# A change to a kernel

A Trainium2 kernel in Tile. Each change is traced through the code before it is run; then its result is given, and at the end why.

## The inputs

From the reference program:

~~~python
D_MODEL = 1024
BATCH = 1
SEQ = 2048
DEPTH = 1
DEC_BATCH = 8
DEC_SEQ = 16
PAST_LEN = 2048
CHUNK = 64
D_A = 1024
D_B = 1024
GMLP_CHUNK = 128
A_GROUPS = 8
A_GROUP_DIM = D_A // A_GROUPS
CONV_WIDTH = 31
CONV_HIST = CONV_WIDTH - 1
EPS = 1e-6
SPLITS = (D_A, 2 * D_A, 3 * D_A, 3 * D_A + D_B, 3 * D_A + 2 * D_B, 3 * D_A + 3 * D_B, 3 * D_A + 3 * D_B + D_MODEL)
IN_COLS = 3 * D_A + 3 * D_B + 2 * D_MODEL
kernel_name = 'streaming_gmlp_conformer_hybrid'
_first_inputs = setup_inputs
_narrow_inputs = setup_inputs
~~~

The reference program's inputs, by name, type and shape:

~~~text
x_prompt: float32 [1, 2048, 1024]
x_sample: float32 [8, 16, 1024]
state_conv: float32 [1, 8, 30, 1024]
c_prompt: float32 [1, 1024]
c_sample: float32 [8, 1024]
w_ada: float32 [1, 1024, 3072]
b_ada: float32 [1, 3072]
norm_g: float32 [1, 1024]
w_in: float32 [1, 1024, 8192]
b_in: float32 [1, 8192]
ln_v_g: float32 [1, 1024]
ln_v_b: float32 [1, 1024]
w_spatial: float32 [1, 8, 128, 128]
b_spatial: float32 [1, 8, 128]
conv_w: float32 [1, 31, 1024]
conv_b: float32 [1, 1024]
ln_c_g: float32 [1, 1024]
ln_c_b: float32 [1, 1024]
w_o_a: float32 [1, 1024, 1024]
w_o_b: float32 [1, 1024, 1024]
w_out: float32 [1, 1024, 1024]
final_g: float32 [1024]
~~~

## The kernel

This version passes the check below. Parts that the changes do not touch are left out, as marked.

~~~python
import heapq
from contextlib import ExitStack
import concourse.bass as bass
import concourse.tile as tile
from concourse import mybir
from concourse._compat import with_exitstack
from concourse.masks import make_identity
F32 = mybir.dt.float32
F32R = mybir.dt.float32r
AF = mybir.ActivationFunctionType
ALU = mybir.AluOpType
PSUM = bass.MemoryType.PSUM
P = 128
D = 1024
KC = D // P
NS = 8
LS = 16
SAMPLE = NS * LS
SEQ = 2048
TAPS = 31
HIST = TAPS - 1
# ... lines 22 to 27 stand in the diff
ADA = [(-3, False, False), (-0.5, True, True), (0.5, False, True), (1.5, False, False)]
XD = -6
# ... lines 30 to 38 stand in the diff
GROUPS = [(0, 768, 0), (0, 768, 768), (SAMPLE, 512, 1536)]
VC = 256
class Val:
    def __init__(self, plan, tag, shape, dt, name):
        self.plan, self.tag, self.shape, self.dt, self.name = plan, tag, shape, dt, name
        self.t = None
        self.uses = 0
        self.free_at = 0.0
        self.parts = {}
    def __getitem__(self, key):
        return self.t[key]
    def part(self, key):
        if key not in self.parts:
            self.parts[key] = Part(self)
        return self.parts[key]
# ... lines 54 to 58 left out
class Op:
    __slots__ = ("eng", "cost", "fn", "vals", "due", "nb", "step", "func", "n_deps", "users",
                 "ready", "seq", "lat")
class Plan:
# ... lines 63 to 77 left out
    def op(self, eng, cost, fn, reads=(), writes=(), due=0.0, nb=-1, step=None, func=None,
           commute=False, lat=0.0):
        o = Op()
        o.eng, o.cost, o.fn, o.due, o.nb, o.step, o.func = eng, cost, fn, due, nb, step, func
        o.lat = lat
        o.users, o.ready, o.seq = [], 0.0, len(self.ops)
        deps = set()
        vals = set()
        for x in reads:
            p = x if isinstance(x, Part) else x.part(None)
            vals.add(p.val)
            deps.update(p.writers)
            p.readers.append(o)
        for x in writes:
            p = x if isinstance(x, Part) else x.part(None)
            vals.add(p.val)
            if commute and p.commuting and not p.readers:
                p.writers.append(o)
                continue
            deps.update(p.readers)
            deps.update(p.writers)
            p.writers, p.readers, p.commuting = [o], [], commute
        deps.discard(o)
        for d in deps:
            d.users.append(o)
        o.n_deps = len(deps)
        o.vals = list(vals)
        for v in vals:
            v.uses += 1
        self.ops.append(o)
        return o
    def run(self):
# ... lines 110 to 122 left out
        at = 0
# ... lines 124 to 207 left out
def c_dve(n):
    return n / 960.0 + 0.13
def c_dve2(n):
    return n / 1920.0 + 0.13
def c_act(n, fixed=0.15):
    return n / 1200.0 + fixed
# ... lines 214 to 216 left out
def encoder_kernel(ctx: ExitStack, tc: tile.TileContext, xT, hist0, cT, w_ada, w_cols, w_v,
# ... lines 218 to 228 left out
    stp = ctx.enter_context(tc.tile_pool(name="st", bufs=2, space=PSUM))
# ... lines 230 to 242 left out
    def kd(shape, name):
        v = plan.val(None, shape, F32, name)
        v.t = drp.tile(shape, F32, name=name)
        v.uses = 1 << 30
        return v
    uid = [0]
    def slot(name, dt=F32):
        uid[0] += 1
        return plan.val("u", [P, UW], dt, f"{name}_{uid[0]}")
# ... lines 252 to 268 left out
    vec = kv([P, 15 * 8 + 24], "vec")
# ... lines 270 to 276 left out
    V_NORM, V_BIN, V_LVG, V_LVB, V_CB, V_LCG, V_LCB, V_FG, V_ADA = 0, 8, 72, 80, 88, 96, 104, 112, 120
    def col(base, j):
        return vec.t[:, base + j:base + j + 1]
    def dma(out_fn, in_ap, writes, nbytes, due=0.0, nb=-1, reads=(), extra=0.0):
        return op("sp", nbytes / 340e3 + extra, lambda: nc.sync.dma_start(out=out_fn(), in_=in_ap),
                  writes=writes, reads=reads, due=due, nb=nb, lat=2.0)
# ... lines 283 to 285 left out
    step_no = [0]
    def new_step():
        step_no[0] += 1
        return step_no[0]
    dma(lambda: cin.t, cT, [cin], 36 * 1024, due=-9)
    dma(lambda: vec.t, vecs, [vec], 64 * 1024, due=-9)
    op("dve", 0.15, lambda: nc.vector.tensor_scalar(
        vec.t[:, V_ADA + 8:V_ADA + 16], vec.t[:, V_ADA + 8:V_ADA + 16], 1.0, None, op0=ALU.add),
       reads=[vec], writes=[vec], due=-9)
    op("pool", 0.5, lambda: make_identity(nc, ident.t), writes=[ident])
    op("dve", 0.1, lambda: nc.vector.tensor_tensor(fold.t, ident.t[:, :9], ident.t[:, 9:18], op=ALU.add),
       reads=[ident], writes=[fold], due=-9)
    op("pool", 0.3, lambda: nc.gpsimd.memset(ones.t, 1.0), writes=[ones])
    op("act", 0.3, lambda: nc.scalar.activation(ones_r.t, ones.t, AF.Copy), reads=[ones], writes=[ones_r],
       due=-6)
    op("pool", 0.2, lambda: nc.gpsimd.memset(half.t, -0.5), writes=[half])
    op("act", 0.3, lambda: nc.scalar.activation(cin.t, cin.t, AF.Silu), reads=[cin], writes=[cin],
       due=-9, func="silu")
    op("dve", 0.2, lambda: nc.vector.tensor_copy(cr.t[:, :, :9], cin.t), reads=[cin], writes=[cr], due=-9)
    op("dve", 0.2, lambda: nc.vector.tensor_tensor(
        cr.t[:, :, 9:], cin.t, cr.t[:, :, :9].bitcast(F32), op=ALU.subtract), reads=[cin, cr], writes=[cr], due=-9)
    def unit(name):
        uid[0] += 1
        return plan.val("ws", [P, D], F32R, f"{name}{uid[0]}")
    def raw(name):
        uid[0] += 1
        return plan.val("wr", [P, D], F32, f"{name}{uid[0]}")
# ... lines 313 to 321 stand in the diff
        def view(v):
            return v.t[:, :n].rearrange("p (a b) -> p a b", a=shape[0])
        dma(lambda: view(wr), src, [wr], n * P * 4, due=due - 2)
        halved(wr, lambda: wr.t[:, :n], wh, lambda: wh.t[:, :n], wl, lambda: wl.t[:, :n], n, due - 0.8)
        return wh, wl, view
    HB = D // 2
    kept = {}
    def weight_pair(wi, gi, due):
        us = [unit(f"w{i}") for i in range(7)]
        if wi in kept:
            store_ = kept[wi]
            for i, u in enumerate(us):
                op("sp", D * 512 / 340e3, lambda i=i, u=u: nc.sync.dma_start(
                    out=u.t.bitcast(F32), in_=store_.t[:, i, :]), reads=[store_.part(i)], writes=[u],
                   due=due - 2.5 + 0.25 * i, lat=2.0)
            return us
        r1, r2, ss = raw("ra"), raw("rb"), raw("rs")
        for r, i in ((r1, wi), (r2, wi + 1)):
            dma(lambda r=r: r.t, w_cols[i], [r], D * 512, due=due - 3)
        def tt(o, oh, a, ah, b, bh, sign, d):
            op("dve", c_dve(HB), lambda: nc.vector.tensor_tensor(
                o.t[:, oh * HB:oh * HB + HB], a.t[:, ah * HB:ah * HB + HB], b.t[:, bh * HB:bh * HB + HB],
                op=ALU.add if sign > 0 else ALU.subtract), reads=[a, b], writes=[o], due=d)
        d = due - 1.3
        halved(r1, lambda: r1.t, us[0], lambda: us[0].t, us[1], lambda: us[1].t, D, d)
        tt(ss, 1, r2, 0, r2, 1, 1, d)
        tt(ss, 0, ss, 1, r1, 0, -1, d + 0.1)
        halved(ss, lambda: ss.t, us[2], lambda: us[2].t, us[3], lambda: us[3].t, D, d + 0.3)
        tt(r2, 0, r1, 0, r2, 0, -1, d + 0.4)
# ... lines 351 to 361 stand in the diff
        for i, u in enumerate(us):
            op("sp", D * 512 / 340e3, lambda i=i, u=u: nc.sync.dma_start(
                out=store_.t[:, i, :], in_=u.t.bitcast(F32)), reads=[u], writes=[store_.part(i)],
               due=due + 0.25 * i, lat=2.0)
        return us
    AW = 256
    def ada(name, q, at, due, whole):
        ps = bank(f"ada{name}{q}")
# ... lines 370 to 376 stand in the diff
                        nc.tensor.matmul(ps.t[:9, :AW], cin.t[:, k, :], w.t[:, z * AW:(z + 1) * AW],
                                         start=(k == 0), stop=(k == KC - 1))
                op("pe", len(ks) * 0.43, mm4, reads=[w, cin], writes=[ps], due=due)
                continue
            wh, wl = slot("wah", F32R), slot("wal", F32R)
            op("act", c_act(m, 0.1), lambda w=w, wh=wh, m=m: nc.scalar.activation(
                wh.t[:, :m], w.t[:, :m], AF.Copy), reads=[w], writes=[wh], due=due)
            op("dve", c_dve(m), lambda w=w, wh=wh, wl=wl, m=m: nc.vector.tensor_tensor(
                wl.t[:, :m], w.t[:, :m], wh.t[:, :m].bitcast(F32), op=ALU.subtract),
               reads=[w, wh], writes=[wl], due=due)
            def mm(wh=wh, wl=wl, ks=ks):
                for z, k in enumerate(ks):
                    for i, x in enumerate((wh, wl)):
                        nc.tensor.matmul(ps.t[:18, :AW], cr.t[:, k, :], x.t[:, z * AW:(z + 1) * AW],
                                         start=(k == 0 and i == 0), stop=(k == KC - 1 and i == 1))
            op("pe", len(ks) * 0.22, mm, reads=[wh, wl, cr], writes=[ps], due=due)
        a = slot("ada")
        rows = 9 if whole else 18
        op("act", 0.35, lambda: nc.scalar.activation(a.t[:rows, :AW], ps.t[:rows, :AW], AF.Copy),
           reads=[ps], writes=[a], due=due)
        def tr():
            for i in range(2):
                nc.tensor.matmul(ps.t[:, AW + 9 * i:AW + 9 * i + 9], a.t[:rows, i * P:(i + 1) * P], fold.t[:rows, :],
# ... lines 400 to 421 left out
    def rstd(ps, nt, due, name, scale=1.0 / D):
# ... lines 423 to 430 left out
    def over_partitions(hi, lo, cuts, due, name, scale=1.0):
# ... lines 432 to 442 left out
    def spread(r, nt, cuts, due, name, direct=False):
# ... lines 444 to 468 left out
    def both(v):
        return [v.part(0), v.part(1)]
    def split(src, n, due, name):
        hi, lo = slot(f"{name}h", F32R), slot(f"{name}l", F32R)
# ... lines 473 to 478 left out
    def product(wi, acts, cuts, name):
        st = new_step()
        wh, wl, _ = weight(w_cols[wi].rearrange("p (k c) -> p k c", k=KC), (KC, P), st, name)
        ps = pair(name)
        state = {"n": 0}
        for k in range(KC):
            hi, lo = acts[k][:2]
            reads = acts[k][2] if len(acts[k]) > 2 else [hi, lo]
            def mm(k=k, hi=hi, lo=lo):
                first, last = state["n"] == 0, state["n"] == KC - 1
                state["n"] += 1
                ks = slice(k * P, (k + 1) * P)
                for i, (a, b) in enumerate(((wh, hi), (wh, lo), (wl, hi))):
                    for z, (c0, cw_) in enumerate(cuts):
                        nc.tensor.matmul(ps.t[:, z, :cw_], a.t[:, ks], b.t[:, c0:c0 + cw_],
                                         start=first and i == 0, stop=last and i == 2)
            op("pe", 3 * len(cuts) * c_mm(cuts[0][1]), mm, reads=[wh, wl, *reads], writes=[ps], due=st + k * 0.1,
               step=st, commute=True)
        return ps, st
    def p2(v, nh):
        return v.t[:, :2 * nh].rearrange("p (a b) -> p a b", a=2)
    def halves(n):
        return [(0, n // 2), (n // 2, n // 2)]
    def strassen(wi, bias, gi, hx, n, name, func=None, table=None, off=0):
        nh = n // 2
        st = new_step()
        st2 = new_step()
        x1h, x1l, x2h, x2l, x3h, x3l, x4 = weight_pair(wi, gi, st)
# ... lines 507 to 511 left out
        def prod(wn, xn, acc, part, first, step, due):
            wh, wl, ho, lo_ = W[wn]
            xs = [hx[xn, k] for k in range(4)]
            def mm():
                for k in range(4):
                    hi, lo, xo, _ = xs[k]
# ... lines 518 to 526 left out
        def snap(i, z, due, f=AF.Identity, t=None):
            op("act", c_act(nh, 0.28), lambda: nc.scalar.activation(half(i, z), B(), f, bias=col(bias, i)),
               reads=[bk, vec], writes=[out[i].part(z)], due=due, func=t)
# ... lines 530 to 537 left out
        op("dve", c_dve(nh), lambda: nc.vector.tensor_tensor(half(1, 1), C(), half(1, 1), op=ALU.add),
# ... lines 539 to 541 left out
        op("dve", c_dve(n), lambda: nc.vector.tensor_tensor(
            out[0].t[:, off:off + n].rearrange("p (a b) -> p a b", a=2), ac.t[:, :, :nh],
            out[0].t[:, off:off + n].rearrange("p (a b) -> p a b", a=2), op=ALU.add),
           reads=[pa, pc, *both(out[0])], writes=both(out[0]), due=st2 + 1)
        snap(1, 0, st2 + 1, func or AF.Identity, table)
        if func:
            op("act", c_act(nh), lambda: nc.scalar.activation(half(1, 1), half(1, 1), func),
               reads=[out[1].part(1)], writes=[out[1].part(1)], due=st2 + 1, func=table)
            op("act", c_act(n), lambda: nc.scalar.activation(
# ... lines 551 to 557 stand in the diff
           reads=parts_ or [v], writes=[a], due=due, lat=2.0)
    def get(x, j, n, due, nb):
        a, v = away[x, j], slot(f"{x}b")
        op("sp", n * 512 / 340e3, lambda: nc.sync.dma_start(out=v.t[:, :n], in_=a.t[:, :n]),
           reads=[a], writes=[v], due=due, nb=nb, lat=2.0)
        return v
    def segments(gi, b0, bn):
        ns, npr, p0 = GROUPS[gi]
        out = []
        if b0 < ns:
            out.append((0, b0, min(bn, ns - b0)))
        if b0 + bn > ns:
            a = max(b0, ns)
            out.append((a - b0, SAMPLE + p0 + a - ns, b0 + bn - a))
        return out
    def load_x(k, gi, b0, bn, due, nb):
        x = slot(f"x{k}")
        def go():
            for o, c, m in segments(gi, b0, bn):
                nc.sync.dma_start(out=x.t[:, o:o + m], in_=xT[k * P:(k + 1) * P, c:c + m])
        op("sp", bn * 512 / 340e3, go, writes=[x], due=due, nb=nb, lat=2.0)
        return x
    class H:
# ... lines 581 to 585 left out
        def parts(self, k, halves_=(0, 1)):
            keys = (self.first if 0 in halves_ else []) + (["pb"] if 1 in halves_ else [])
            return [v.part(x) for v in (self.hi[k], self.lo[k]) for x in keys]
    def prepare(gi, due, nb, dr=None):
        ns, npr, _ = GROUPS[gi]
# ... lines 591 to 606 left out
        for k in range(KC):
            x = xs[k]
            dk = due + k * 0.1 if nb >= 0 else ADA[k // 2][0] + 0.05
            hi, lo = h.hi[k], h.lo[k]
# ... lines 611 to 638 left out
    def combined(h, due):
        n, nh = h.n, h.nh
# ... lines 641 to 676 left out
        def place(d):
# ... lines 678 to 680 left out
    W_U, W_GA, W_GLA, W_GLB, W_GB, W_MA, W_MB, W_OA, W_OB, W_OUT = (8 * i for i in range(10))
    B_U, B_GA, B_GLA, B_GLB, B_GB, B_MA, B_MB = (V_BIN + 8 * i for i in (0, 2, 3, 4, 5, 6, 7))
# ... lines 683 to 685 left out
    def mixing_setup():
# ... lines 687 to 692 left out
        for h in range(2):
# ... lines 694 to 697 left out
            for i in range(4):
                j = 4 * h + i
                op("dve", 0.27, lambda i=i, j=j, ps=ps: nc.vector.scalar_tensor_tensor(
                    mix.t[:, j, :], ps.t[:, i * P:(i + 1) * P], col(V_LVB, j), mix.t[:, j, :],
                    op0=ALU.mult, op1=ALU.add), reads=[ps, mix, vec], writes=[mix.part(j)], due=7)
    def sample_blocks(due):
        blocks = [slot("wmsA"), slot("wmsB")]
        for b, (j0, nj) in zip(blocks, ((0, 6), (6, 2))):
            op("pool", 1.0, lambda b=b, nj=nj: nc.gpsimd.memset(b.t[:, :nj * P], 0.0), writes=[b], due=due)
            for s in range(NS):
                op("sp", 0.2, lambda b=b, s=s, j0=j0, nj=nj: nc.sync.dma_start(
                    out=b.t[s * LS:(s + 1) * LS, :nj * P].rearrange("p (j q) -> p j q", q=P)[
                        :, :, s * LS:(s + 1) * LS],
                    in_=wsT[:LS, j0:j0 + nj, :LS]), reads=[b], writes=[b.part(s)], due=due, lat=2.0)
# ... lines 712 to 715 left out
    def group(gi, h, prep_next):
        ns, npr, p0 = GROUPS[gi]
        n = ns + npr
        nt, nh = n // P, n // 2
        last = gi == len(GROUPS) - 1
        cuts = halves(n)
        s0 = step_no[0]
        ssum = slot("dsum")
        goff = ns - HIST if ns else 0
# ... lines 725 to 731 stand in the diff
                   reads=[hist[gi - 1].part(j)] + ([gs.part("b")] if ns else []), writes=[g.part("h")],
                   due=sta + 2)
            op("act", 0.2, lambda: nc.scalar.activation(
                hist[gi].t[:, j, :], g.t[:, goff + npr:goff + npr + HIST], AF.Copy), reads=gb2,
               writes=[hist[gi].part(j)], due=sta + 3)
            put("g", j, g, npr + HIST, sta + 3, [g.part("h"), *gb2], goff)
            if ns:
                put("gs", j, gs, NS * SW, sta + 3, [gs.part("h"), gs.part("b")])
        def conv(j, at):
            g = get("g", j, npr + HIST, at - 0.5, int(at) - 3)
            if ns:
                gs = get("gs", j, NS * SW, at - 0.5, int(at) - 3)
                g3 = lambda: gs.t[:, :NS * SW].rearrange("p (s l) -> p s l", l=SW)
            dw = slot(f"dw{j}")
            op("act", c_act(npr, 0.28), lambda: nc.scalar.activation(
                dw.t[:, ns:n], g.t[:, :npr], AF.Identity, bias=col(V_CB, j), scale=cw.t[:, j, 0:1]),
               reads=[g, cw, vec], writes=[dw.part("p")], due=at)
            if ns:
                op("act", c_act(ns, 0.28), lambda: nc.scalar.activation(
                    dw.t[:, :ns].rearrange("p (s l) -> p s l", l=LS), g3()[:, :, :LS], AF.Identity,
                    bias=col(V_CB, j), scale=cw.t[:, j, 0:1]), reads=[gs, cw, vec],
                   writes=[dw.part("s")], due=at)
            for q in range(1, TAPS):
                d = at + CONV_LATE + q * CONV_RATE
                if ns:
                    op("dve", c_dve(ns), lambda q=q: nc.vector.scalar_tensor_tensor(
                        dw.t[:, :ns].rearrange("p (s l) -> p s l", l=LS), g3()[:, :, q:q + LS],
                        cw.t[:, j, q:q + 1], dw.t[:, :ns].rearrange("p (s l) -> p s l", l=LS),
                        op0=ALU.mult, op1=ALU.add), reads=[gs, cw], writes=[dw.part("s")], due=d)
                op("dve", c_dve(npr), lambda q=q: nc.vector.scalar_tensor_tensor(
                    dw.t[:, ns:n], g.t[:, q:q + npr], cw.t[:, j, q:q + 1], dw.t[:, ns:n],
                    op0=ALU.mult, op1=ALU.add), reads=[g, cw], writes=[dw.part("p")], due=d)
            dp = [dw.part("p"), dw.part("s")] if ns else [dw.part("p")]
            d = at + CONV_LATE + TAPS * CONV_RATE
            if j == 0:
                op("act", c_act(n), lambda: nc.scalar.activation(ssum.t[:, :n], dw.t[:, :n], AF.Copy),
                   reads=dp, writes=[ssum], due=at)
            else:
                op("dve", c_dve(n), lambda: nc.vector.tensor_tensor(
# ... lines 771 to 789 stand in the diff
            for i in range(2):
                j = 2 * q + i
                g, sig = gs_[i], sgs[i]
                gb2 = both(g)
                gsf = g3 = None
                if ns:
                    gs = slot(f"gs{j}")
                    gsf = [gs.part("h"), gs.part("b")]
                    def g3(gs=gs):
                        return gs.t[:, :NS * SW].rearrange("p (s l) -> p s l", l=SW)
                    dma(lambda gs=gs: gs.t[:, :NS * SW], hist0[j], gsf, P * NS * SW * 4, due=sta - 1)
                    op("dve", c_dve(ns), lambda g3=g3, g=g, sig=sig: nc.vector.tensor_tensor(
                        g3()[:, :, HIST:], g.t[:, :ns].rearrange("p (s l) -> p s l", l=LS),
                        sig.t[:, :ns].rearrange("p (s l) -> p s l", l=LS), op=ALU.mult),
                       reads=[*gb2, *both(sig)], writes=[gs.part("b")], due=sta + 1.5)
                    store(ncs[j], lambda gs=gs: gs.t[:, :NS * SW], gsf, P * NS * SW * 4, sta + 20)
                op("dve", c_dve(npr), lambda g=g, sig=sig: nc.vector.tensor_tensor(
# ... lines 807 to 818 stand in the diff
        dma(lambda: bvB.t[:, :256], bv_row[:, 768:].to_broadcast([P, 256]), [bvB], 256 * P * 4, due=step_no[0] + 4, nb=step_no[0] - 4)
        trips = [list(range(t, min(t + 3, nt))) for t in range(0, nt, 3)]
        stats = [small(f"vst{i}") for i in range((nt + 1) // 2)]
        vt = []
        for c in range(D // VC):
            c0 = c * VC
            ws_ = []
            for kb in range(2):
                src = w_v[kb * HB:(kb + 1) * HB, c0:c0 + VC].rearrange("(k p) c -> p k c", p=P)
                ws_.append(weight(src, (4, VC), step_no[0] + 1, "v"))
            row = []
            bsrc, boff = (bvB, 0) if c == 3 else (bvA, c0)
            for ti, ts in enumerate(trips):
                st = new_step()
                ps = pair(f"v{gi}_{c}_{ti}")
                m = len(ts)
                for i, t in enumerate(ts):
                    def mm(i=i, t=t, ps=ps, ws_=ws_):
                        o = ps.t.rearrange("p a b -> p (a b)")[:, i * VC:(i + 1) * VC]
                        sl = slice(t * P, (t + 1) * P)
                        for k in range(KC):
                            wh, wl, view = ws_[k // 4]
                            for z, (a, b) in enumerate(((h.hi[k], wh), (h.lo[k], wh), (h.hi[k], wl))):
# ... lines 842 to 881 left out
        for c in range(4):
            for ti, ts in enumerate(trips):
                v = vt[c][ti]
                for i, t in enumerate(ts):
                    op("act", c_act(VC, 0.28), lambda v=v, i=i, t=t: nc.scalar.activation(
                        v.t[:, i * VC:(i + 1) * VC], v.t[:, i * VC:(i + 1) * VC], AF.Identity,
                        bias=rv.t[:, 8 + t:9 + t], scale=rv.t[:, t:t + 1]), reads=[rv, v],
                       writes=[v.part(i)], due=dst_ + 0.5 + c)
        if ns:
            for c in range(4):
                v = vt[c][0]
                c0 = c * VC
                gb_, o_ = slot("lvg"), slot("vo")
                op("sp", 1.2, lambda gb_=gb_, c0=c0: nc.sync.dma_start(
                    out=gb_.t[:, :2 * VC].rearrange("p (a b) -> p a b", a=2),
                    in_=lnv_rows[:, c0:c0 + VC].unsqueeze(0).to_broadcast([P, 2, VC])),
                   writes=[gb_], due=dst_ + 4 + c, nb=s0 + 8, lat=2.0)
                op("dve", c_dve(VC), lambda v=v, gb_=gb_, o_=o_: nc.vector.tensor_tensor(
                    o_.t[:, :VC], v.t[:, :VC], gb_.t[:, :VC], op=ALU.mult), reads=[v.part(0), gb_],
                   writes=[o_], due=dst_ + 4 + c)
                op("dve", c_dve(VC), lambda gb_=gb_, o_=o_: nc.vector.tensor_tensor(
                    o_.t[:, :VC], o_.t[:, :VC], gb_.t[:, VC:2 * VC], op=ALU.add), reads=[o_, gb_],
                   writes=[o_], due=dst_ + 4 + c)
# ... lines 905 to 911 stand in the diff
            ps = pair(f"s{gi}_{j}")
            def mm():
                flat_ = ps.t.rearrange("p a b -> p (a b)")
                for t in range(nt):
                    v = vt[c][t // 3]
                    b = (t % 3) * VC + off
                    if ns and t == 0:
                        blk, jj = (blocks[0], j) if j < 6 else (blocks[1], j - 6)
                        rhs = blk.t[:, jj * P:(jj + 1) * P]
                    else:
                        rhs = wm.t[:, j, :]
                    nc.tensor.matmul(flat_[:, t * P:(t + 1) * P], v.t[:, b:b + P], rhs, start=True, stop=True)
            reads = [wm] + [vt[c][t // 3].part(t % 3) for t in range(nt)] + (blocks if ns else [])
            op("pe", nt * 0.217, mm, reads=reads, writes=[ps], due=st, step=st)
            r = slot(f"r{j}")
            flat = lambda: ps.t.rearrange("p a b -> p (a b)")
            if ns:
                op("dve", c_dve(ns), lambda: nc.vector.scalar_tensor_tensor(
                    r.t[:, :ns].rearrange("p (s l) -> p s l", l=LS),
                    flat()[:, :ns].rearrange("p (s l) -> p s l", l=LS), col(V_LVG, j),
                    mix.t[:, j, :LS].unsqueeze(1).to_broadcast([P, NS, LS]), op0=ALU.mult, op1=ALU.add),
                   reads=[ps, mix.part(j), vec], writes=[r], due=st + 1.5, commute=True)
            op("dve", c_dve(npr), lambda: nc.vector.scalar_tensor_tensor(
                r.t[:, ns:n].rearrange("p (t q) -> p t q", q=P),
# ... lines 936 to 952 stand in the diff
            for i in range(2):
# ... lines 954 to 971 stand in the diff
            gate_away(W_GB, B_GB, q, "gb", AF.Silu, "silu")
        sA = step_no[0]
        ya = [split(get("ya", k, n, sA - 2 + k * 0.1, sA - 3), n, sA - 0.5 + k * 0.1, f"ya{k}") for k in range(KC)]
        ma = []
        for j in range(KC):
            ps, st = product(W_OA + j, ya, cuts, f"oa{gi}_{j}")
            m = get("ma", j, n, st, st - 1)
            op("dve", c_dve(n), lambda m=m, ps=ps: nc.vector.tensor_tensor(
                p2(m, nh), ps.t[:, :, :nh], p2(m, nh), op=ALU.mult), reads=[ps, m],
               writes=[m], due=st + 1.5)
            ma.append(m)
        dl = sA + LN_DUE
        dws = [get("dw", j, n, dl + 1 + j * 0.1, s0 + 30) for j in range(KC)]
        dparts = [[d] for d in dws]
        mb_ = over_partitions(*split(ssum, n, dl, "dm"), cuts, dl + 1, "dm", 1.0 / D)
        qs = slot("dq")
        for j in range(KC):
            op("dve", c_dve(n), lambda j=j: nc.vector.tensor_tensor(
                dws[j].t[:, :n], dws[j].t[:, :n], mb_.t[:, :n], op=ALU.subtract),
               reads=both(mb_) + dparts[j], writes=dparts[j], due=dl + 2 + j * 0.1)
            sq = qs if j == 0 else slot("dsq")
            op("act", c_act(n), lambda j=j, sq=sq: nc.scalar.activation(
# ... lines 994 to 1000 left out
        for j in range(KC):
            dw = dws[j]
# ... lines 1003 to 1025 left out
        for oc in ([(0, 384)], [(384, 256)]) if last else (cuts,):
            b0, bn = oc[0][0], sum(w for _, w in oc)
# ... lines 1028 to 1030 left out
            for j in range(KC):
                ps, st = product(W_OUT + j, ms, oc, f"out{gi}_{b0}_{j}")
                x = load_x(j, gi, b0, bn, st, st - 1)
                gate = mods["gate"]
                if nsr:
                    op("dve", c_dve(ns), lambda j=j, ps=ps: nc.vector.tensor_tensor(
                        ps.t[:, 0, :ns].rearrange("p (s l) -> p s l", l=LS),
                        ps.t[:, 0, :ns].rearrange("p (s l) -> p s l", l=LS),
                        gate.t[:, j, 1:].unsqueeze(2).to_broadcast([P, NS, LS]), op=ALU.mult),
                       reads=[ps, gate.part(j)], writes=[ps], due=st + 1.4)
                    op("dve", c_dve(ns), lambda x=x, ps=ps: nc.vector.tensor_tensor(
                        x.t[:, :ns], ps.t[:, 0, :ns], x.t[:, :ns], op=ALU.add), reads=[ps, x],
                       writes=[x], due=st + 1.5)
                    op("dve", c_dve(bn - ns), lambda j=j, x=x, ps=ps, bn=bn: nc.vector.scalar_tensor_tensor(
                        x.t[:, ns:bn], ps.t[:, 0, ns:bn], gate.t[:, j, 0:1], x.t[:, ns:bn],
                        op0=ALU.mult, op1=ALU.add), reads=[ps, x, gate.part(j)], writes=[x], due=st + 1.5)
                else:
                    op("dve", c_dve(bn), lambda j=j, x=x, ps=ps, m=len(oc), bw=bw, bn=bn:
                       nc.vector.scalar_tensor_tensor(
                           x.t[:, :bn].rearrange("p (a b) -> p a b", a=m), ps.t[:, :m, :bw], gate.t[:, j, 0:1],
                           x.t[:, :bn].rearrange("p (a b) -> p a b", a=m), op0=ALU.mult, op1=ALU.add),
                       reads=[ps, x, gate.part(j)], writes=[x], due=st + 1.5)
                sq = acc if j == 0 else slot("ysq")
                op("act", c_act(bn), lambda x=x, sq=sq, bn=bn: nc.scalar.activation(
                    sq.t[:, :bn], x.t[:, :bn], AF.Square), reads=[x], writes=[sq], due=st + 2)
                if j:
                    op("dve", c_dve(bn), lambda sq=sq, acc=acc, bn=bn: nc.vector.tensor_tensor(
# ... lines 1058 to 1064 stand in the diff
            r = spread(rstd(colsum(acc, bt, df, "ys"), bt, df, "yr"), bt, local, df, "y", direct=end)
            for j in range(KC):
# ... lines 1067 to 1073 stand in the diff
                op("sp", bn * 512 / 340e3, out_y, reads=[y], due=df + 2, lat=2.0)
        if last:
            store(ncp, lambda: hist[gi].t, [hist[gi].part(j) for j in range(KC)], 120 * 1024, df)
        return nxt
    for q in range(4):
        due, scale_whole, shift_whole = ADA[q]
        ada("scale", q, 4 * q * D, due, scale_whole)
        ada("shift", q, (4 * q + 2) * D, due, shift_whole)
# ... lines 1082 to 1088 stand in the diff
                return None
            return prepare(gi + 1, due=s + PREP_DUE, nb=s + PREP_NB)
        h = group(gi, h, prep_next)
    plan.run()
def kernel(x_prompt, x_sample, state_conv, c_prompt, c_sample, w_ada, b_ada, norm_g,
           w_in, b_in, ln_v_g, ln_v_b, w_spatial, b_spatial, conv_w, conv_b,
           ln_c_g, ln_c_b, w_o_a, w_o_b, w_out, final_g):
    import numpy as np
    import concourse.bacc as bacc
    from concourse.bass_utils import run_bass_kernel_spmd
    def blocked(w):
        w = np.asarray(w)
        return w.reshape(KC, P, -1, P).transpose(2, 1, 0, 3).reshape(-1, P, D)
# ... lines 1102 to 1104 left out
    cols = np.concatenate([w_in0[:, :D], w_in0[:, 2 * D:]], axis=1)
    a4 = np.asarray(w_ada)[0].reshape(KC, P, 3, 4, 256)
    arrays = {
        "xT": np.concatenate([np.asarray(x_sample).reshape(SAMPLE, D), np.asarray(x_prompt)[0]], 0).T,
# ... lines 1109 to 1143 left out
~~~

## The check

Each version is built for the chip and then run in the instruction-level simulator with its race detector on. The run must end, and the outputs must be finite and agree with the reference within bounds. A version can fail by a data race, a semaphore race, a deadlock, NaN or inf, wrong values, a read of memory that it has not written, or a refusal by the build. The simulator fills memory that was never written with NaN and refuses most reads of bytes that still belong to an earlier tile. Tile gives a tile its slot at its first write; tiles of one tag take their slots in the order in which the code first writes them, while other ready work may be reordered; a deadlock over slots is found when the kernel is built.

## Change 1, to the kernel above

~~~diff
--- before.py
+++ after.py
@@ -22,6 +22,8 @@
 EPS = 1e-6
 SW = HIST + LS
 UW = 800
+C_ADD = 1.2
+L_ADD = 3.8
 NSLOT = 47
 NRAW = 5
 NUNIT = 9
@@ -30,9 +32,9 @@
 DR = -2.8
 CONV_RATE = 0.08
 CONV_LATE = 4
-CONV_FROM = (2, 12, 30)
-CONV_STEP = (7, 6.3, 4.2)
-GATE_AT = 5
+CONV_FROM = 14
+CONV_STEP = 6
+GATE_AT = 36
 LN_DUE = 0
 PREP_DUE = 14
 PREP_NB = 1
@@ -313,9 +315,10 @@
     def halved(src, src_ap, hi, hi_ap, lo, lo_ap, n, due):
         op("act", c_act(n, 0.1), lambda: nc.scalar.activation(hi_ap(), src_ap(), AF.Copy),
            reads=[src], writes=[hi], due=due)
-        op("dve", c_dve(n), lambda: nc.vector.tensor_tensor(
-            lo_ap(), src_ap(), hi_ap().bitcast(F32), op=ALU.subtract),
-           reads=[src, hi], writes=[lo], due=due + 0.1)
+        op("act", c_act(n, 0.1), lambda: nc.scalar.activation(lo_ap(), hi_ap().bitcast(F32), AF.Copy, scale=-1.0),
+           reads=[hi], writes=[lo], due=due + 0.05)
+        op("pool", C_ADD, lambda: nc.gpsimd.dma_start(out=lo_ap().bitcast(F32), in_=src_ap(), accum_op=ALU.add),
+           reads=[src], writes=[lo], due=due + 0.1, lat=L_ADD)
     def weight(src, shape, due, name):
         n = shape[0] * shape[1]
         wr, wh, wl = raw("wr"), unit("wh"), unit("wl")
@@ -351,11 +354,7 @@
         halved(r2, lambda: r2.t, us[4], lambda: us[4].t, us[5], lambda: us[5].t, D, d + 0.7)
         tt(r1, 1, r1, 1, ss, 0, -1, d + 0.8)
         x4 = us[6]
-        op("act", c_act(HB, 0.1), lambda: nc.scalar.activation(x4.t[:, :HB], r1.t[:, HB:], AF.Copy),
-           reads=[r1], writes=[x4], due=d + 1.1)
-        op("dve", c_dve(HB), lambda: nc.vector.tensor_tensor(
-            x4.t[:, HB:], r1.t[:, HB:], x4.t[:, :HB].bitcast(F32), op=ALU.subtract),
-           reads=[r1, x4], writes=[x4], due=d + 1.2)
+        halved(r1, lambda: r1.t[:, HB:], x4, lambda: x4.t[:, :HB], x4, lambda: x4.t[:, HB:], HB, d + 1.1)
         if gi + 1 == len(GROUPS):
             return us
         store_ = kept[wi] = kd([P, 7, D], f"kept{wi}")
@@ -370,7 +369,8 @@
         for ks in (range(0, 3), range(3, 6), range(6, 8)):
             m = len(ks) * AW
             w = slot("wa")
-            dma(lambda w=w, m=m: w.t[:, :m], w_ada[:, at + ks[0] * AW:at + ks[0] * AW + m], [w], m * P * 4, due=due)
+            dma(lambda w=w, m=m: w.t[:, :m], w_ada[:, at + ks[0] * AW:at + ks[0] * AW + m], [w], m * P * 4, due=due,
+                nb=due - 2 if name == "gate" else -1)
             if whole:
                 def mm4(w=w, ks=ks):
                     for z, k in enumerate(ks):
@@ -551,7 +551,7 @@
                 out[0].t[:, off:off + n], out[0].t[:, off:off + n], func),
                reads=both(out[0]), writes=both(out[0]), due=st2 + 1.1, func=table)
         return out, st2
-    away = {(x, j): kd([P, UW], f"away_{x}{j}") for x in ("ya", "ma", "gb", "mb", "dw", "g", "gs") for j in range(KC)}
+    away = {(x, j): kd([P, UW], f"away_{x}{j}") for x in ("ya", "ma", "gb", "mb", "dw", "g", "gs", "r") for j in range(KC)}
     def put(x, j, v, n, due, parts_=None, off=0):
         a = away[x, j]
         op("sp", n * 512 / 340e3, lambda: nc.sync.dma_start(out=a.t[:, :n], in_=v.t[:, off:off + n]),
@@ -725,7 +725,7 @@
         def conv_rows(j, g, gs, sta):
             gb2 = both(g)
             if gi == 0:
-                op("pool", 0.2, lambda: nc.gpsimd.memset(g.t[:, :HIST], 0.0), writes=[g.part("h")], due=sta + 2)
+                op("pool", 0.2, lambda: nc.gpsimd.memset(g.t[:, :HIST], 0.0), writes=[g.part("h")], due=sta + 2, nb=sta - 1)
             else:
                 op("act", 0.2, lambda: nc.scalar.activation(
                     g.t[:, goff:goff + HIST], hist[gi - 1].t[:, j, :], AF.Copy),
@@ -771,19 +771,6 @@
                     ssum.t[:, :n], ssum.t[:, :n], dw.t[:, :n], op=ALU.add),
                    reads=[ssum, *dp], writes=[ssum], due=d)
             put("dw", j, dw, n, d, dp)
-        def glu_plain(j):
-            psb, stb = product(W_GLB + j, hall, cuts, f"glb{gi}_{j}")
-            sig = slot(f"sg{j}")
-            op("act", c_act(n), lambda: nc.scalar.activation(
-                p2(sig, nh), psb.t[:, :, :nh], AF.Sigmoid, bias=col(B_GLB, j)), reads=[psb, vec], writes=[sig],
-               due=stb + 1.5, func="sigmoid")
-            psa, sta = product(W_GLA + j, hall, cuts, f"gla{gi}_{j}")
-            g = slot(f"g{j}")
-            op("dve", c_dve(n), lambda: nc.vector.scalar_tensor_tensor(
-                g.t[:, HIST:HIST + n].rearrange("p (a b) -> p a b", a=2), psa.t[:, :, :nh],
-                col(B_GLA, j), p2(sig, nh), op0=ALU.add, op1=ALU.mult),
-               reads=[psa, sig, vec], writes=both(g), due=sta + 1.5)
-            conv_rows(j, g, None, sta)
         def glu(q):
             sgs, _ = block(W_GLB, B_GLB, q, "glb", AF.Sigmoid, "sigmoid")
             gs_, sta = block(W_GLA, B_GLA, q, "gla", off=0 if ns else HIST)
@@ -807,12 +794,7 @@
                     g.t[:, goff + HIST:goff + HIST + npr], g.t[:, goff + HIST:goff + HIST + npr],
                     sig.t[:, ns:n], op=ALU.mult), reads=[*gb2, *both(sig)], writes=gb2, due=sta + 1.5)
                 conv_rows(j, g, gs if ns else None, sta)
-        if gi == 0:
-            hall = [(h.hi[k], h.lo[k], h.parts(k)) for k in range(KC)]
-            for j in range(KC):
-                glu_plain(j)
-                conv(j, s0 + CONV_FROM[gi] + CONV_STEP[gi] * j)
-        hx, place = combined(h, step_no[0] + (4 if gi == 0 else 1))
+        hx, place = combined(h, step_no[0] + 1)
         blocks = sample_blocks(step_no[0] + 2) if ns else None
         bvA, bvB = slot("bvA"), slot("bvB")
         dma(lambda: bvA.t[:, :768], bv_row[:, 0:768].to_broadcast([P, 768]), [bvA], 768 * P * 4, due=step_no[0] - 0.5, nb=step_no[0] - 4)
@@ -905,7 +887,6 @@
                 store(vout[:, c0:c0 + VC], lambda o_=o_: o_.t[:, :VC], [o_], VC * 512, dst_ + 5 + c)
         def block(base, bias, q, name, func=None, table=None, off=0):
             return strassen(base + 2 * q, bias + 2 * q, gi, hx, n, f"{name}{q}", func, table, off)
-        prods = [None] * KC
         def mixed(j):
             st = new_step()
             c, off = j // 2, (j % 2) * P
@@ -936,17 +917,12 @@
                 flat()[:, ns:n].rearrange("p (t q) -> p t q", q=P), col(V_LVG, j),
                 mix.t[:, j, :].unsqueeze(1).to_broadcast([P, npr // P, P]), op0=ALU.mult, op1=ALU.add),
                reads=[ps, mix.part(j), vec], writes=[r], due=st + 1.5, commute=True)
-            pr = prods[j]
-            op("dve", c_dve(n), lambda: nc.vector.tensor_tensor(
-                pr.t[:, :n], pr.t[:, :n], r.t[:, :n], op=ALU.mult), reads=[*both(pr), r], writes=both(pr), due=st + 2)
-            put("ya", j, pr, n, st + 2.5, both(pr))
-        def glus():
-            for q in range(4):
-                glu(q)
-                for j in (2 * q, 2 * q + 1):
-                    conv(j, s0 + CONV_FROM[gi] + CONV_STEP[gi] * j)
-        if gi == 1:
-            glus()
+            put("r", j, r, n, st + 2)
+        for q in range(4):
+            glu(q)
+            for j in (2 * q, 2 * q + 1):
+                conv(j, s0 + CONV_FROM + CONV_STEP * j)
+                mixed(j)
         for q in range(4):
             gu, _ = block(W_U, B_U, q, "u", AF.Gelu_apprx_tanh, "gelu")
             sg, stg = block(W_GA, B_GA, q, "ga", AF.Silu, "silu")
@@ -954,18 +930,15 @@
                 op("dve", c_dve(n), lambda a=gu[i], b=sg[i]: nc.vector.tensor_tensor(
                     a.t[:, :n], a.t[:, :n], b.t[:, :n], op=ALU.mult), reads=both(gu[i]) + both(sg[i]),
                    writes=both(gu[i]), due=stg + 2)
-                prods[2 * q + i] = gu[i]
-            if q:
-                mixed(2 * q - 2)
-                mixed(2 * q - 1)
+                r = get("r", 2 * q + i, n, stg - 1, stg - 3)
+                op("dve", c_dve(n), lambda a=gu[i], r=r: nc.vector.tensor_tensor(
+                    a.t[:, :n], a.t[:, :n], r.t[:, :n], op=ALU.mult), reads=[*both(gu[i]), r],
+                   writes=both(gu[i]), due=stg + 2.2)
+                put("ya", 2 * q + i, gu[i], n, stg + 2.5, both(gu[i]))
         def gate_away(base, bias, q, x, func, table):
             o, st = block(base, bias, q, x, func, table)
             for i in range(2):
                 put(x, 2 * q + i, o[i], n, st + 2.5, both(o[i]))
-        mixed(KC - 2)
-        mixed(KC - 1)
-        if gi == 2:
-            glus()
         for q in range(4):
             gate_away(W_MA, B_MA, q, "ma", AF.Sigmoid, "sigmoid")
             gate_away(W_MB, B_MB, q, "mb", AF.Sigmoid, "sigmoid")
@@ -1058,7 +1031,7 @@
                         acc.t[:, :bn], acc.t[:, :bn], sq.t[:, :bn], op=ALU.add), reads=[acc, sq], writes=[acc],
                        due=st + 2)
                 ys.append(x)
-            df = step_no[0] + 3
+            df = step_no[0] + (3 if last else 0.6)
             bt = bn // P
             local = [(c - b0, w) for c, w in oc]
             end = last and b0 + bn == n
@@ -1067,7 +1040,7 @@
                 y = ys[j]
                 op("dve", c_dve(bn), lambda y=y, j=j, r=r, bn=bn: nc.vector.scalar_tensor_tensor(
                     y.t[:, :bn], y.t[:, :bn], col(V_FG, j), r.t[:, :bn], op0=ALU.mult, op1=ALU.mult),
-                   reads=[y, vec] + [r.part(i) for i in range(len(oc))], writes=[y], due=df + (1 if b0 + bn == n else 4))
+                   reads=[y, vec] + [r.part(i) for i in range(len(oc))], writes=[y], due=df + (4 if last and b0 + bn < n else 1))
                 def out_y(y=y, j=j, b0=b0, bn=bn):
                     for o, c, m in segments(gi, b0, bn):
                         nc.sync.dma_start(out=yT[j * P:(j + 1) * P, c:c + m], in_=y.t[:, o:o + m])
@@ -1082,7 +1055,7 @@
     h = prepare(0, due=0, nb=-1, dr=DR)
     mixing_setup()
     for q in range(4):
-        ada("gate", q, (16 + 2 * q) * D, GATE_AT + q, False)
+        ada("gate", q, (16 + 2 * q) * D, GATE_AT + 4 * q, False)
     for gi in range(len(GROUPS)):
         def prep_next(s, gi=gi):
             if gi + 1 == len(GROUPS):
~~~

### Trace

1. Hunks in order.
 - Constants: `C_ADD`, `L_ADD` added; `CONV_FROM` and `CONV_STEP` become scalars; `GATE_AT` goes from 5 to 36.
 - `halved`: the DVE subtract becomes an ACT negated copy plus a Pool accumulating DMA into `lo`.
 - `weight_pair`: `x4` (us[6]) now goes through `halved`, with both halves in one unit.
 - `ada`: `nb` for the gate loads.
 - `away`: eight more DRAM tiles, "r".
 - `conv_rows`: `nb=sta - 1` on the group 0 memset.
 - `glu_plain` and its group 0 branch removed; `combined` due changed.
 - `prods` removed; `mixed` ends in `put("r", ...)`; one glu/conv/mixed loop for all groups.
 - U/GA loop: `get("r")`, a multiply, and the `ya` put.
 - `df`, the final due and the gate due spacing change.

2. `halved` arithmetic. ACT writes `hi = round(src)` into an F32R unit. ACT then writes `lo = Copy(hi * -1.0)`; the Trainium skill gives ACTIVATE as func(scale*in+bias), so this is -hi, exact because hi is already rounded. The DMA adds src: lo = src - hi. The old code gave the same difference, then rounded it to F32R. A 24-bit mantissa less its rounded head leaves a short tail, and any extra low bits are far below what a three-term split product needs. The values hold.

3. Is the DMA legal? It is `nc.gpsimd.dma_start(... accum_op=ALU.add)`, and the Trainium skill's DMA page puts accumulation on the GpSimd queue only, which is where this sits. Dtypes: `src_ap()` is an F32 `raw` tile and `lo_ap().bitcast(F32)` is F32, so there is no cast. That bitcast on a DMA destination also occurs in `out=u.t.bitcast(F32)` on the kept path, whose bytes feed matmuls as F32R, so a DMA writer of an F32R operand from an internal tile is already accepted by the build. Both ends are SBUF. Shapes: n=1024 for `(KC, P)` and for `(4, VC)`, and 512 for x4; rows are contiguous and 128 partitions lead. No destination element is named twice. The 1024 elements per row are under the 2048 limit for CCE.

4. Is the accumulate's read of its destination ordered? The page warns that nothing holds the bytes between its read and its write. In Plan, the ACT negation writes `[lo]`; the DMA has `writes=[lo]`, so `deps.update(p.writers)` holds that ACT op and emission keeps the order. Tile then sees an ACT write and a DMA write to the same bytes and places the semaphore. Later matmuls read `wl`, whose only recorded writer is now the DMA, so they wait for its completion. All n columns of `lo` are written before the add, so no NaN fill is added.

5. The raw tiles are now read by a slow DMA. Sequence for one pair: `halved(r1)`, tt into ss, `halved(ss)`, tt r2, `halved(r2)`, `tt(r1, 1, r1, 1, ss, 0)`, x4. Could `tt(r1, 1, ...)` overwrite r1 while the first DMA reads it? The DMA declares `reads=[src]`, so it is in r1's readers, and the tt's `writes=[o]` takes `deps.update(p.readers)`. The same holds for `tt(r2, 0, ...)`, which writes r2 before that tile is split. `halved(ss)` reads ss after both of its halves are written. Slot reuse waits for the DMA reader as for any access.

6. x4: hi and lo are the same Val. Op 1 writes x4; op 2 reads and writes x4, becoming its own reader, which `deps.discard(o)` removes; op 3 writes x4 after op 2. Columns: hi [0,512), negation [512,1024), DMA source `r1[:, 512:]` into [512,1024). This matches the old layout. The kept store `reads=[u]` follows op 3. No fault.

7. Pool queue. It now carries memsets and DMA issues that wait on ACT. Could this form a cycle? Every Pool op is emitted after its Plan dependencies, so its waits point at earlier instructions. Group 0's `g.t[:, :HIST]` memset writes columns 0..29 while strassen writes 30..797 (off=HIST, n=768, below UW=800). The regions are disjoint; `put("g", ...)` reads "h" and both halves. Its `nb=sta - 1` is a step that is reached before the block's second step number, so it cannot hold the plan for ever on the printed lines. `run` is left out.

8. Group 0 through `glu(q)`: ns=0, so `off = HIST`, `goff = 0`, and the multiply covers [30,798) with `sig.t[:, 0:768]`. This is group 1's shape in the passing code. `conv_rows` for gi 0 does not touch `hist[-1]`; it writes `hist[0]` from g columns 768..797, which group 1 reads. `weight_pair` now fills `kept` for the GLU weights in group 0, and groups 1 and 2 return early; the key is wi, so the names match. `hall` is used only in the removed block, and W_GLA/W_GLB remain in use.

9. New order: for q=0, `glu(0)`, `conv(0)`, `mixed(0)`, `conv(1)`, `mixed(1)`; the last trip is q=3 with j=6 and 7. Who writes what `mixed` reads? `vt[c][...]` is complete before this loop, with the normalising ACT ops writing `v.part(i)`, which `reads` lists as `part(t % 3)`. `wm`, `mix.part(j)` and `blocks` are all set up earlier in program order. For group 2, `blocks` are read earlier than before, though they are due before all of V and `mixed(0)` comes after the V steps and four glu steps. The join of the `b.part(s)` writers with a whole read is in lines left out and cannot be checked; the diff does not alter it.

10. r through DRAM: the two DVE ops write `r[:, :ns]` and `r[:, ns:n]` with `commute=True`; both sit in writers, so `put("r", ...)`, reading part None, waits for both. `get("r", 2 * q + i, n, ...)` reads the same away tile, all n columns, after the put; j=0..7 are all stored before the U loop is written. The next group's put waits for this group's readers through `writes=[a]`. The lambda binds `r=r` and `a=gu[i]`. The product gu*sg*r stored as "ya" is the same as before; the multiply writes `both(gu[i])`, which the put lists. Good.

11. Slots: r leaves for DRAM instead of gu waiting for `mixed`, so fewer long holders. GLU tiles g, gs and dw also go through DRAM. In group 0 the steps are 8 for V, 16 for GLU, 8 mixed, 16 U/GA, 24 gates: 72, with the last conv due at s0+14+42=56, before sA. Whether 47 "u" slots suffice is decided in `run`, left out. The demand resembles group 1 of the passing code, which also ran all glus before U with `vt` alive.

12. Gate: dues 36, 40, 44, 48, `nb` 34 to 46; group 0 passes more than 72 steps before W_OUT reads `gate.part(j)`, and the dependency holds anyway. Only the load has `nb`; the PSUM bank is taken at the first matmul, after the load, so it is not held early. Other names get -1, the old default.

13. `df` and the final due are priorities only; the data edges are unchanged. `ys` tiles stay until `out_y`, as before.

14. Weighing. The riskiest access is the accumulating DMA into `lo`: ordered by `writes=[lo]` after the ACT negation, on the one queue that may accumulate, with equal F32 dtypes. What remains is unseen slot scheduling, with deadlock as the likeliest way to fail, and a build rule on F32R writers that the kept path argues against. The forecast is a pass.

Verdict before the run: it passes the check (chance of passing: 75 in 100).

### Result

The version passed the check. It also gave the right result on a Trainium2 chip.

## Why change 1 passed

A near version read memory that it had not written, or went out of bounds:

~~~text
RuntimeError: Attempt to read data for sbuf tensor w6327_2635 (id: 304) accessed memory that's potentially conflicting with
  - wl311_2270 (line 184, id: 287)
~~~

From that version to this one (the hunks that bear on the fault; 10 others are left out):

~~~diff
--- before.py
+++ after.py
@@ -355,5 +355,5 @@
         tt(r1, 1, r1, 1, ss, 0, -1, d + 0.8)
         x4 = us[6]
-        halved(r1, lambda: r1.t[:, HB:], x4.part(0), lambda: x4.t[:, :HB], x4.part(1), lambda: x4.t[:, HB:], HB, d + 1.1)
+        halved(r1, lambda: r1.t[:, HB:], x4, lambda: x4.t[:, :HB], x4, lambda: x4.t[:, HB:], HB, d + 1.1)
         if gi + 1 == len(GROUPS):
             return us
~~~

The easiest break is the whole-tile record of `x4`. The rule, from the printed code: `op` draws its edges from the writers of one Part, and `part(None)` and `part(0)` are separate entries made by `if key not in self.parts`. The body of `Part` is left out, but callers naming halves through `both(...)` fit this.

This version passes plain `x4` as `hi` and `lo`, so the ACT copy, the negation and the accumulating DMA all write `part(None)`. The kept store's `reads=[u]` reads that same record and follows them.

The near version passed `x4.part(0)` and `x4.part(1)`. The store's `part(None)` then has no writers, so it may be emitted before any write to the unit; the matmul reads are likely in the same state, their lines being left out. Its message names `w6327_2635`: `unit(f"w{i}")` with i = 6 plus a running number, so us[6], the `x4` unit. The bytes still belonged to `wl311_2270`, a unit from the same "ws" tag. That is a read before the first write.

For the other units, `halved` already names the whole `wh`, `wl` or `us[i]`. The `lo` add itself is ordered by `writes=[lo]` after the negation and goes out on the GpSimd queue, which the DMA page requires for accumulation.

The trace in hindsight. Step 6 decided it: both halves in one Val, and "The kept store `reads=[u]` follows op 3". It did not say that splitting the record into parts would drop that edge.

Step 11 stops short: "the last conv due at s0+14+42=56". That is the `at` of conv(7), s0 + 56; its last operations are due at s0 + 56 + 4 + 31 × 0.08 = s0 + 62.48. This is still before s0 + 72, so the conclusion stands.

Step 9 is wrong that the blocks "are due before all of V": `sample_blocks(step_no[0] + 2)` makes them due from the second of V's eight steps on. That is still before `mixed(0)`, and the `reads` of `mixed` name the blocks.

Steps 7, 11 and 13 rest on `run`, and step 9 on the `b.part(s)` join, all left out. The pass settles slot deadlock, the F32R destination under DMA, and that join for this build.

To carry over. When an edit routes a tile's writes through a helper in a scheduler with per-part records, check that each later reader names the same part as the writers; a whole-tile read does not see writers recorded under other keys.
